# A change to a kernel

A Trainium2 kernel in Tile. Each change is traced through the code before it is run; then its result is given, and at the end why.

## The inputs

From the reference program:

~~~python
D_MODEL = 1024
BATCH = 1
SEQ = 1024
DEPTH = 1
DEC_BATCH = 1
DEC_SEQ = 1024
PAST_LEN = 128
N_META = 16
GRID_W = 64
HEAD_DIM = 64
N_Q_HEADS = 8
N_KV_HEADS = 2
ATTN_WIDTH = N_Q_HEADS * HEAD_DIM
KV_WIDTH = N_KV_HEADS * HEAD_DIM
LRU_WIDTH = D_MODEL - ATTN_WIDTH
LRU_BLOCKS = 8
LRU_BLOCK_W = LRU_WIDTH // LRU_BLOCKS
IN_WIDTH = ATTN_WIDTH + 2 * KV_WIDTH + 2 * LRU_WIDTH
CONV_W = 4
CONV_LEFT = 2
LRU_C = 8.0
ROPE_AXIS_DIM = HEAD_DIM // 2
ROPE_THETA = 10000.0
Q_BLOCK = 128
FFN_HIDDEN = -(-8 * D_MODEL // (3 * 256)) * 256
EPS = 1e-6
kernel_name = "hymba_griffin_axial_gqa_encoder"
_drawn_inputs = setup_inputs
def setup_inputs(seed: int = 0) -> dict:
    key = jax.random.key(seed)
    ks = jax.random.split(key, 24)
    f32 = jnp.float32
    nrm = lambda k, shape, scale: scale * jax.random.normal(k, shape, f32)
    gain = lambda k, shape: 1.0 + 0.02 * jax.random.normal(k, shape, f32)
    u = jax.random.uniform(ks[14], (DEPTH, 2, LRU_WIDTH), f32, minval=0.9, maxval=0.999)
    s = u ** (1.0 / LRU_C)
    lru_lam = jnp.log(s) - jnp.log1p(-s)
    return {
        "x_prompt": jax.random.normal(ks[0], (BATCH, SEQ, D_MODEL), f32),
        "x_sample": jax.random.normal(ks[1], (DEC_BATCH, DEC_SEQ, D_MODEL), f32),
        "meta_tokens": nrm(ks[2], (N_META, D_MODEL), 1.0),
        "norm_mix_g": gain(ks[3], (DEPTH, D_MODEL)),
        "w_in": nrm(ks[4], (DEPTH, D_MODEL, IN_WIDTH), D_MODEL ** -0.5),
        "q_norm_g": gain(ks[5], (DEPTH, HEAD_DIM)),
        "k_norm_g": gain(ks[6], (DEPTH, HEAD_DIM)),
        "conv_w": nrm(ks[7], (DEPTH, CONV_W, LRU_WIDTH), CONV_W ** -0.5),
        "conv_b": nrm(ks[8], (DEPTH, LRU_WIDTH), 0.01),
        "lru_w_a": nrm(ks[9], (DEPTH, 2, LRU_BLOCKS, LRU_BLOCK_W, LRU_BLOCK_W), LRU_BLOCK_W ** -0.5),
        "lru_b_a": nrm(ks[10], (DEPTH, 2, LRU_WIDTH), 0.01),
        "lru_w_x": nrm(ks[11], (DEPTH, 2, LRU_BLOCKS, LRU_BLOCK_W, LRU_BLOCK_W), LRU_BLOCK_W ** -0.5),
        "lru_b_x": nrm(ks[12], (DEPTH, 2, LRU_WIDTH), 0.01),
        "lru_lam": lru_lam,
        "attn_out_g": gain(ks[15], (DEPTH, ATTN_WIDTH)),
        "lru_out_g": gain(ks[16], (DEPTH, LRU_WIDTH)),
        "w_out": nrm(ks[17], (DEPTH, D_MODEL, D_MODEL), D_MODEL ** -0.5),
        "norm_ffn_g": gain(ks[18], (DEPTH, D_MODEL)),
        "w_gate_up": nrm(ks[19], (DEPTH, D_MODEL, 2 * FFN_HIDDEN), D_MODEL ** -0.5),
        "w_down": nrm(ks[20], (DEPTH, FFN_HIDDEN, D_MODEL), FFN_HIDDEN ** -0.5),
        "final_norm_g": gain(ks[21], (D_MODEL,)),
    }
def setup_inputs(seed=0):
    import zlib
    import numpy as np
    out = dict(_drawn_inputs(seed))
    spreads = {}
    factors = {'q_norm_g': 4.66,
     'k_norm_g': 4.675,
     'lru_b_a': 21.95,
     'lru_b_x': 8.0,
     'attn_out_g': 14.993,
     'lru_out_g': 15.025,
     'norm_ffn_g': 5.18,
     'final_norm_g': 7.489}
    for name, (base, spread) in spreads.items():
        noise = np.random.default_rng([zlib.crc32(name.encode()), seed]).standard_normal(out[name].shape)
        drawn = base * np.exp(spread * noise) if base else spread * noise
        out[name] = __import__('jax').numpy.asarray(drawn.astype(out[name].dtype))
    for name, factor in factors.items():
        out[name] = (out[name] * factor).astype(out[name].dtype)
    return out
~~~

## The kernel

This version passes the check below. Parts that the changes do not touch are left out, as marked.

~~~python
from contextlib import ExitStack
import concourse.bass as bass
import concourse.tile as tile
from concourse import mybir
from concourse._compat import with_exitstack
from concourse.masks import make_identity
F32 = mybir.dt.float32
F32R = mybir.dt.float32r
AF = mybir.ActivationFunctionType
ALU = mybir.AluOpType
AX = mybir.AxisListType
PSUM = bass.MemoryType.PSUM
P = 128
D = 1024
KD = D // P
NT = 1024
TT = NT // P
NM = 16
L = NT + NM
HD = 64
NH = 8
NKV = 2
LW = 512
CT = LW // P
HID = 2816
NHT = HID // P
EPS = 1e-6
LRU_C = 8.0
K_AT = 3
TK = 1.1
GELU_A = 0.044715
GELU_S = 0.7978845608028654
NEG = -3.0e38
class Engine:
    COST = {
        "act": lambda op, n, a: 0.06 + n * 0.00087,
        "dve": lambda op, n, a: 0.07 + n * (0.00052 if op in ("tensor_copy", "tensor_scalar", "memset") else 0.00104),
        "pool": lambda op, n, a: 0.10 + n * (0.165 if ALU.pow in a else 0.0012 if op == "tensor_copy" else 0.00225),
        "pe": lambda op, n, a: max(0.107, n * 0.000417),
    }
    def __init__(self, eng, kind, plan):
        self.eng, self.kind, self.plan, self.free = eng, kind, plan, 0.0
    def __getattr__(self, op):
        fn = getattr(self.eng, op)
        if op == "dma_start":
            return fn
        def emit(*args, **kw):
            r = fn(*args, **kw)
            out = kw.get("out", args[0] if args else None)
            n = 1
            for d in out.shape[1:]:
                n *= d
            cost = self.COST[self.kind](op, n, args)
            plan = self.plan
            if self.kind == "pe":
                plan.now += cost
            else:
                other = plan.dep if plan.by is not self else 0.0
                self.free = max(self.free, plan.now, other) + cost
                plan.dep, plan.by = self.free + 0.1, self
                plan.end = max(plan.end, plan.dep)
            return r
        return emit
class Plan:
    def __init__(self):
        self.now = self.dep = self.end = 0.0
        self.by = None
        self.tasks = []
    def spawn(self, g, wait=0.0):
        self.tasks.append([self.now + wait, g])
        return g
    def tick(self, us=0.0):
        self.now += us
        for e in list(self.tasks):
            if e[0] <= self.now + 1e-6:
                self.dep = self.end = 0.0
                self.by = None
                try:
                    wait = next(e[1])
                    e[0] = max(self.now + 0.2, self.end) if wait is None else self.now + wait
                except StopIteration:
                    self.tasks.remove(e)
        self.dep = self.end = 0.0
    def live(self, *gs):
        return any(e[1] is g for e in self.tasks for g in gs)
    def wait_for(self, cond):
        while not cond():
            self.now = max(self.now, min(e[0] for e in self.tasks))
            self.tick()
    def finish(self, *gs):
        self.wait_for(lambda: not self.live(*gs))
    def drain(self):
        while self.tasks:
            self.finish(*[e[1] for e in self.tasks])
@with_exitstack
def hymba_kernel(ctx, tc, ins, outs, dbg=None):
# ... lines 97 to 101 left out
    spawn, tick, live, wait_for, finish, drain = (
        plan.spawn, plan.tick, plan.live, plan.wait_for, plan.finish, plan.drain)
    sb = ctx.enter_context(tc.tile_pool(name="sb", bufs=1))
    ctx.enter_context(tc.manual_schedule())
    def slot(tag, shape, dt=F32, name=None):
        return sb.tile(shape, dt, tag=tag, name=name or tag)
    def fv(ap):
        return ap.bitcast(F32)
    def dump(name, ap):
        if dbg is not None and name in dbg:
            sync.dma_start(out=dbg[name], in_=ap)
    idf = sb.tile([P, P], F32, name="idf")
    make_identity(nc, idf)
    ones2 = sb.tile([P, 2], F32, name="ones2")
    dve.memset(ones2, 1.0)
    onec = ones2[:, 0:1]
    negh = sb.tile([P, TT], F32, name="negh")
    dve.memset(negh, -0.5)
    sm = ctx.enter_context(tc.tile_pool(name="sm", bufs=4))
    ropeC = {n: sb.tile([P, TT, HD], F32, name="ropeC" + n) for n in "qk"}
    ropeS = {n: sb.tile([P, TT, HD], F32, name="ropeS" + n) for n in "qk"}
    gk_b = sb.tile([P, HD], F32, name="gk_b")
    meta_lru = sb.tile([P, CT, NM], F32, name="meta_lru")
    convw = sb.tile([P, CT, 4], F32, name="convw")
    convb = sb.tile([P, CT], F32, name="convb")
    hb_a = sb.tile([P, 2, CT], F32, name="hb_a")
    hb_x = sb.tile([P, 2, CT], F32, name="hb_x")
    c2 = sb.tile([P, 2, CT], F32, name="c2")
    c2n = sb.tile([P, 2, CT], F32, name="c2n")
    c2d = sb.tile([P, 2, CT], F32, name="c2d")
    g_att = sb.tile([P, CT], F32, name="g_att")
    g_lru = sb.tile([P, CT], F32, name="g_lru")
    kmeta = sb.tile([NM, P], F32, name="kmeta")
    vmeta = sb.tile([NM, NKV, P], F32R, name="vmeta")
    def bcast_rows(ap, n=P):
        return ap[None, :].to_broadcast([n, ap.shape[0]])
# ... lines 138 to 162 left out
    def setup_lru():
# ... lines 164 to 176 left out
        dve.tensor_scalar(hb_x, hb_x, 0.5, None, ALU.mult)
        w = lambda i: arena[:, 264 + 8 * i:272 + 8 * i].rearrange("p (d c) -> p d c", d=2)
        ab, e, t, t2, acc, mx = (w(i) for i in range(6))
        dve.scalar_tensor_tensor(ab, lam, -1.0, lam, ALU.mult, ALU.max)
# ... lines 181 to 196 left out
    def rstd(src_ss, n, width, cols=1):
        ms = sm.tile([P, cols], F32, tag=f"ms{cols}", name="ms")
        pool.tensor_scalar(ms[:n], src_ss, 1.0 / width, EPS, ALU.mult, ALU.add)
        r = sm.tile([P, cols], F32, tag=f"rs{cols}", name="rs")
        pool.tensor_tensor(r[:n], ms[:n], negh[:n, :cols], ALU.pow)
        return r
    class WStream:
        def __init__(self, items, lo_eng):
            self.items = items
            self.n_load = 0
            self.n_split = 0
            self.raw = {}
            self.out = {}
            self.lo_eng = lo_eng
        def load(self):
            i = self.n_load
            if i >= len(self.items):
                return
            self.n_load += 1
            raw = slot(f"wr{i % 2}", [P, 4, 256], name="wraw")
            for dst, src in self.items[i]:
                sync.dma_start(out=raw[:, :, dst], in_=src)
            self.raw[i] = raw
        def split(self):
            i = self.n_split
            if i >= len(self.items):
                return
            self.n_split += 1
            raw = self.raw.pop(i)
            hi = slot(f"wh{i % 2}", [P, 4, 256], F32R, name="whi")
            lo = slot(f"wl{i % 2}", [P, 4, 256], F32R, name="wlo")
            act.copy(hi, raw)
            self.lo_eng(i).tensor_tensor(lo, raw, fv(hi), ALU.subtract)
            self.out[i] = (hi, lo)
        def prime(self, n_split=1):
            self.load()
            self.load()
            for _ in range(n_split):
                self.split()
        def take(self, i, ahead=True):
            if ahead:
                while self.n_split < min(i + 2, len(self.items)):
                    self.split()
                    self.load()
            return self.out.pop(i)
    def wcols(w, kh, c0, n):
        return w[kh * 512:(kh + 1) * 512, c0:c0 + n].rearrange("(k p) c -> p k c", p=P)
    def mm3(out, lh, ll, rh, rl, first, last):
        pe.matmul(out, lhsT=lh, rhs=rh, start=first, stop=False)
        pe.matmul(out, lhsT=lh, rhs=rl, start=False, stop=False)
        pe.matmul(out, lhsT=ll, rhs=rh, start=False, stop=last)
    def chain(*gs):
        for g in gs:
            yield from g
    S_Q = [f"s{i}" for i in range(4)]
    S_Z = [f"s{i}" for i in range(4, 8)]
    S_K, S_C, S_CH, S_CL, S_XIN, S_GW, S_GR = (f"s{i}" for i in range(10, 17))
# ... lines 254 to 256 left out
    def norm_task(src, dst, g_b, n):
        ss = sm.tile([P, 1], F32, tag="ss", name="ss")
        act.activation(dst[:n], src[:n], AF.Square, accum_out=ss[:n])
        r = rstd(ss[:n], n, D)
        yield 1.5
        dve.scalar_tensor_tensor(dst[:n], src[:n], r[:n], g_b[:n], ALU.mult, ALU.mult)
    def trans_half(mk, xn, xs, c0, n, hf):
        tp = mk([P, 4, P], "tp")
        for i in range(4):
            k = hf * 4 + i
            pe.transpose(tp[:, i, :n], xn[:n, k * P:(k + 1) * P], idf[:n, :n])
        hi, lo = xs[hf][:, :, c0:c0 + n], xs[2 + hf][:, :, c0:c0 + n]
        act.copy(hi, tp[:, :, :n])
        dve.tensor_tensor(lo, tp[:, :, :n], fv(hi), ALU.subtract)
    class Trunk:
        pass
    def p1_begin(T, b):
        T.x = ins["x"][b]
# ... lines 275 to 281 left out
        for c0 in (512, 256):
            for kh in range(2):
                items.append([(slice(0, 256), wcols(w_in, kh, c0, 256))])
        T.ws = WStream(items, lambda i: pool if 2 <= i < 10 else dve)
        T.xs = [slot(t, [P, 4, L], F32R, name="xs" + t) for t in X4]
        T.g = sm.tile([P, D], F32, tag="rope", name="gmix", bufs=1)
        T.xt = {}
        T.xn = {}
        T.xt_tags = [S_CH, S_CL] + ([S_K] if b == 0 else [])
        T.xn_tags = [S_XIN, S_GW] + (["V"] if b == 0 else [])
        T.nbuf = len(T.xt_tags)
    def xload(T, t):
        T.xt[t] = slot(T.xt_tags[t % T.nbuf], [P, D], name="xt")
        sync.dma_start(out=T.xt[t], in_=T.x[t * P:(t + 1) * P, :])
    def xnorm(T, t):
        T.xn[t] = slot(T.xn_tags[t % T.nbuf], [P, D], name="xn")
        yield from norm_task(T.xt.pop(t), T.xn[t], T.g, P)
        if t + T.nbuf < TT:
            xload(T, t + T.nbuf)
    def xprep(T, mk, gap):
        nx = spawn(xnorm(T, 0))
        for t in range(TT):
            while live(nx):
                yield
            if t + 1 < TT:
                nx = spawn(xnorm(T, t + 1))
            for hf in range(2):
                trans_half(mk, T.xn[t], T.xs, NM + t * P, P, hf)
                yield gap
            T.ready = t + 1
    def p1(T, b):
        T.st = ExitStack()
        ps = T.ps = T.st.enter_context(tc.tile_pool(name="ps", bufs=1, space=PSUM))
        st = ExitStack()
        ps_a = st.enter_context(tc.tile_pool(name="ps_a", bufs=1, space=PSUM))
        T.tset, T.ti = (0, 1, 2), 0
        def bank(tag, shape, name):
            return (ps_a if tag[0] == "a" else ps).tile(shape, F32, tag=tag, name=name)
        def bank_t(shape, name):
            T.ti += 1
            return bank(f"t{T.tset[T.ti % len(T.tset)]}", shape, name)
        T.bank, T.bank_t = bank, bank_t
        ws, xs = T.ws, T.xs
        def xk(k):
            return xs[k // 4][:, k % 4], xs[2 + k // 4][:, k % 4]
        qtok = [slot(S_Q[i], [P, 2, 512], name=f"qtok{i}") for i in range(4)]
        def norm_rope(ps, dst, C, S, nt, H, tags, prev, done):
            n = nt * H * HD
            act.activation(dst, ps, AF.Square)
            ss = sm.tile([P, nt * H], F32, tag=f"ssh{nt * H}", name="ssh")
            dve.tensor_reduce(ss.rearrange("p (t h) -> p t h", t=nt), dst.rearrange("p t (h d) -> p t h d", d=HD),
                              AX.X, ALU.add)
            r = rstd(ss, P, HD, nt * H)
            yield 2.0 + 0.17 * nt * H
            while live(*prev):
                yield
            tmp = slot(tags, [P, D], name="ropet")
            xnn, sq = tmp[:, 0:n], tmp[:, 512:512 + n]
            for t in range(nt):
                dve.tensor_tensor(
                    xnn[:, t * H * HD:(t + 1) * H * HD].rearrange("p (h d) -> p h d", d=HD),
                    ps[:, t, :].rearrange("p (h d) -> p h d", d=HD),
                    r[:, t * H:(t + 1) * H][:, :, None].to_broadcast([P, H, HD]), ALU.mult)
            done.append(1)
            def swapped(eng, bb):
                for t in range(nt):
                    sl = slice(t * H * HD, (t + 1) * H * HD)
                    xv = xnn[:, sl].rearrange("p (h a b c) -> p h a b c", a=2, b=2, c=16)
                    sv = sq[:, sl].rearrange("p (h a b c) -> p h a b c", a=2, b=2, c=16)
                    Sv = S[:, t].rearrange("p (a b c) -> p a b c", a=2, b=2)
                    eng.tensor_tensor(
                        sv[:, :, :, bb, :], xv[:, :, :, 1 - bb, :],
                        Sv[:, :, bb, :][:, None].to_broadcast([P, H, 2, 16]), ALU.mult)
            swapped(dve, 1)
            yield 0.4 * nt
            pool.tensor_tensor(
                dst.rearrange("p t (h d) -> p t h d", d=HD), xnn.rearrange("p (t h d) -> p t h d", t=nt, d=HD),
                C[:, :, None, :].to_broadcast([P, nt, H, HD]), ALU.mult)
            swapped(pool, 0)
            yield 2.4 * n / 512
            dve.tensor_tensor(dst, dst, sq.rearrange("p (t d) -> p t d", t=nt), ALU.add)
        r_tasks, r_done, live_c = [], {}, {}
        def q_post(ps, t, nt, qc, tags):
            yield from norm_rope(ps, qtok[t // 2][:, t % 2:t % 2 + nt, qc * 256:(qc + 1) * 256],
                                 ropeC["q"][:, t:t + nt, :], ropeS["q"][:, t:t + nt, :], nt, 4,
                                 tags[len(r_tasks) % 2], r_tasks[-2:-1], r_done.setdefault((qc, t), []))
        def kv_post(ps, t, nt, tags):
            vs = ps[:, :, 128:256].rearrange("p t (v d) -> p t v d", v=NKV)
            act.copy(vst[:, t:t + nt, :, 0:HD], vs)
            dve.tensor_tensor(vst[:, t:t + nt, :, HD:P], vs, fv(vst[:, t:t + nt, :, 0:HD]), ALU.subtract)
            yield from norm_rope(ps[:, :, 0:128], ktok[:, t:t + nt, :], ropeC["k"][:, t:t + nt, :],
                                 ropeS["k"][:, t:t + nt, :], nt, NKV, tags[len(r_tasks) % 2], r_tasks[-2:-1],
                                 r_done.setdefault((2, t), []))
        def kv_meta_post(kp):
            vs = kp[:, 128:256].rearrange("p (v d) -> p v d", v=NKV)
            act.copy(vmeta[:, :, 0:HD], vs)
            dve.tensor_tensor(vmeta[:, :, HD:P], vs, fv(vmeta[:, :, 0:HD]), ALU.subtract)
            tmp = T.arena[:NM, 7424:7680]
            act.copy(tmp[:, 128:256], kp[:, 0:128])
            act.activation(tmp[:, 0:128], tmp[:, 128:256], AF.Square)
            ss = sm.tile([P, NKV], F32, tag="ssh2", name="ssh")
            dve.tensor_reduce(ss[:NM], tmp[:, 0:128].rearrange("p (h d) -> p h d", d=HD), AX.X, ALU.add)
            r = rstd(ss[:NM], NM, HD, NKV)
            yield 2.0
            for v in range(NKV):
                dve.scalar_tensor_tensor(
                    kmeta[:, v * HD:(v + 1) * HD], tmp[:, 128 + v * HD:128 + (v + 1) * HD],
                    r[:NM, v:v + 1], gk_b[:NM], ALU.mult, ALU.mult)
        def conv_done(ct):
            wait_for(lambda: ct in live_c)
            finish(live_c[ct])
        def tok_half(ps, c0, n, wh, wl, hf, first, last):
            for k in range(4):
                xh, xl = xk(hf * 4 + k)
                mm3(ps, xh[:, c0:c0 + n], xl[:, c0:c0 + n], wh[:, k, :], wl[:, k, :],
                    first and k == 0, last and k == 3)
        def tok_mm(wbase, order, post, ready=None, meta=None, mid=None):
            banks = []
            if meta:
                T.tset = (0, 1)
                mp = bank("t2", [NM, 256], "mp")
            for kh in range(2):
                wh, wl = ws.take(wbase + kh)
                for t in range(TT):
                    i = t // 2
                    if kh == 0 and t % 2 == 0:
                        if ready:
                            ready(order[i])
                        banks.append(bank(order[i], [P, 2, 256], "qp"))
                    tok_half(banks[i][:, t % 2, :], NM + t * P, P, wh, wl, kh,
                             kh == 0 and t % 2 == 0, kh == 1 and t % 2 == 1)
                    if t % 2 == 1 and kh == 1:
                        conv_done(CT - 1)
                        r_tasks.append(spawn(post(banks[i], t - 1)))
                    tick()
                    if mid:
                        mid(kh, t)
                if meta:
                    tok_half(mp, 0, NM, wh, wl, kh, kh == 0, kh == 1)
            if meta:
                r_tasks.append(spawn(meta(mp)))
                T.tset = (0, 1, 2)
        w0, w1 = ws.take(0, False), ws.take(1, False)
        def xm_task():
            xm = slot(S_C, [P, D], name="xm")
            xmn = slot("H", [P, D], name="xmn")
            sync.dma_start(out=xm[:NM], in_=ins["meta_tokens"])
            yield 3.0
            yield from norm_task(xm, xmn, T.g, NM)
            yield 1.5
            for hf in range(2):
                trans_half(bank_t, xmn, xs, 0, NM, hf)
        if b == 0:
            n0, n1 = xnorm(T, 0), xnorm(T, 1)
            for g in (n0, n1, n0, n1):
                next(g, None)
            xm = spawn(xm_task(), 12.0)
            rp, lr = spawn(setup_rope()), spawn(setup_lru())
        for t in range(TT + 1):
            if b == 0 and t + 2 < TT:
                nx = spawn(xnorm(T, t + 2))
            kp = bank(f"d{t % 2}", [P, 1, 256], "qp0")
            for hf in range(2):
                if b == 0 and t < TT:
                    trans_half(bank_t, T.xn[t], xs, NM + t * P, P, hf)
                tick()
                if t:
                    tok_half(kp[:, 0], NM + (t - 1) * P, P, *(w0, w1)[hf], hf, hf == 0, hf == 1)
                tick()
            if t:
                if b == 0:
                    finish(rp)
                r_tasks.append(spawn(q_post(kp, t - 1, 1, 0, S_Z[0:2])))
            if b == 0 and t < TT:
                finish(nx)
        if b == 0:
            finish(xm, lr)
        r0_tasks = list(r_tasks)
        ktok = slot(S_K, [P, TT, P], name="ktok")
        vst = slot("V", [P, TT, NKV, P], F32R, name="vst")
        arena = T.arena = slot("H", [P, 8192], name="arena")
        z = {}
        NB_ = L + NT
        la, lv, lw = (arena[:, i * NB_:(i + 1) * NB_] for i in range(3))
        ltr = [arena[:, 3 * NB_ + 512 * i:3 * NB_ + 512 * (i + 1)] for i in range(2)]
        gwr = slot(S_GR, [P, 4, P], name="gwr")
        pool.memset(gwr, 0.0)
        xin = slot(S_XIN, [P, L + 4], name="xin")
        pool.memset(xin[:, 0:2], 0.0)
        pool.memset(xin[:, L + 2:L + 3], 0.0)
        cs = slot(S_C, [P, L], name="c")
        ch = slot(S_CH, [P, L], F32R, name="ch")
        cl = slot(S_CL, [P, L], F32R, name="cl")
        gwt = slot(S_GW, [P, 2, 4, P], F32R, name="gwt")
        cnt = [0]
        def gw_load(ct):
            for e in range(2):
                for i, nm in enumerate(("lru_w_a", "lru_w_x")):
                    sync.dma_start(
                        out=gwr[e * 64:(e + 1) * 64, 2 * i:2 * i + 2, e * 64:(e + 1) * 64],
                        in_=ins[nm][0, :, 2 * ct + e].rearrange("d i j -> i d j"))
        def gate_task(ct, d, c0, c1):
            n = c1 - c0
            o = c0 if d == 0 else NT + c0
            if n == NM:
                tr = arena[:, 8192 - NM:]
            else:
                tr = ltr[cnt[0] % 2]
                cnt[0] += 1
            a, v, w_ = la[:, o:o + n], lv[:, o:o + n], lw[:, o:o + n]
            for i, (dst, hb) in enumerate(((tr, hb_a), (v, hb_x))):
                gp = bank_t([P, 512], "gp")
                m = 2 * i + d
                mm3(gp[:, :n], gwt[:, 0, m, :], gwt[:, 1, m, :], ch[:, c0:c1], cl[:, c0:c1], True, True)
                act.activation(dst, gp[:, :n], AF.Tanh, scale=0.5, bias=hb[:, d, ct:ct + 1])
            yield 2.0
            act.activation(a, tr, AF.Exp, scale=c2[:, d, ct:ct + 1], bias=c2[:, d, ct:ct + 1])
            act.activation(tr, tr, AF.Tanh, scale=c2n[:, d, ct:ct + 1], bias=c2n[:, d, ct:ct + 1])
            if ct < CT - 1:
                pool.tensor_tensor(w_, a, a, ALU.mult)
            else:
                act.activation(w_, a, AF.Square)
            dve.scalar_tensor_tensor(v, v, 1.0, cs[:, c0:c1], ALU.add, ALU.mult)
            yield 2.4
            dve.scalar_tensor_tensor(w_, w_, 1.0, tr, ALU.add, ALU.mult)
        def conv_task(ct):
            act.copy(gwt[:, 0], gwr)
            pool.tensor_tensor(gwt[:, 1], gwr, fv(gwt[:, 0]), ALU.subtract)
            if ct + 1 < CT:
                gw_load(ct + 1)
            dve.tensor_scalar(cs, xin[:, 0:L], convw[:, ct, 0:1], convb[:, ct:ct + 1], ALU.mult, ALU.add)
            dve.scalar_tensor_tensor(cs, xin[:, 1:1 + L], convw[:, ct, 1:2], cs, ALU.mult, ALU.add)
            yield 1.5
            dve.scalar_tensor_tensor(cs, xin[:, 2:2 + L], convw[:, ct, 2:3], cs, ALU.mult, ALU.add)
            dve.scalar_tensor_tensor(cs, xin[:, 3:3 + L], convw[:, ct, 3:4], cs, ALU.mult, ALU.add)
            yield 2.0
        sf, sr = slice(0, L), slice(L, NB_)
        live_f, live_r, live_g, live_z = {}, {}, {}, {}
        def lru_task(ct):
            while ct and live(*live_g[ct - 1]):
                yield
            live_c[ct] = spawn(conv_task(ct))
            yield
            while live(live_c[ct]):
                yield
            act.copy(ch, cs)
            dve.tensor_tensor(cl, cs, fv(ch), ALU.subtract)
            yield 2.0
            live_g[ct] = []
            for i, (d, c0, c1) in enumerate([(0, 0, NM), (0, NM, NM + 512), (0, NM + 512, L),
                                             (1, NM + 512, L), (1, NM, NM + 512)]):
                if ct and i == 0:
                    while live(live_f[ct - 1]):
                        yield
                if ct and i == 3:
                    while live(live_r[ct - 1]):
                        yield
                while i > 2 and live(live_g[ct][i - 2]):
                    yield
                live_g[ct].append(spawn(gate_task(ct, d, c0, c1)))
                if i:
                    yield 2.4
            while live(*live_g[ct]):
                yield
            yield 0.6
            for sg in (sf, sr):
                act.activation(lw[:, sg], lw[:, sg], AF.Sqrt)
            yield 2.4
            rec = sm.tile([P, NT], F32, tag="rope", name="rec", bufs=1)
            def fwd():
                dve.tensor_tensor(lv[:, sf], lv[:, sf], lw[:, sf], ALU.mult)
                dve.tensor_tensor_scan(lv[:, 0:NM], la[:, 0:NM], lv[:, 0:NM], 0.0, ALU.mult, ALU.add)
                yield 1.2
                dve.tensor_tensor_scan(rec, la[:, NM:L], lv[:, NM:L], lv[:, NM - 1:NM], ALU.mult, ALU.add)
            def rev():
                yield 2.4
                dve.tensor_tensor(lv[:, sr], lv[:, sr], lw[:, sr], ALU.mult)
                yield 1.2
                dve.tensor_tensor_scan(lv[:, sr][:, ::-1], la[:, sr][:, ::-1], lv[:, sr][:, ::-1], 0.0,
                                       ALU.mult, ALU.add)
                yield 2.4
                (pool if ct < CT - 1 else dve).tensor_tensor(rec, rec, lv[:, sr], ALU.add)
            live_f[ct] = spawn(fwd())
            live_r[ct] = spawn(rev())
            yield
            while live(live_f[ct], live_r[ct], *live_z[ct]):
                yield
            yield 2.5
            dve.scalar_tensor_tensor(z[ct], z[ct], 0.25, rec, ALU.mult, ALU.mult)
        def gelu_task(ct, o, r0):
            t = z[ct][:, r0:r0 + 512]
            act.activation(t, o, AF.Square)
            dve.tensor_scalar(t, t, GELU_A, 1.0, ALU.mult, ALU.add)
            dve.tensor_tensor(t, o, t, ALU.mult)
            yield 1.8
            act.activation(t, t, AF.Tanh, scale=GELU_S)
            dve.scalar_tensor_tensor(t, t, 1.0, o, ALU.add, ALU.mult)
        lin_chunks = [(0, 348), (348, 694), (694, L)] if b == 0 else [(NM, NM + 512), (NM + 512, L)]
        def lru_mm(ct, wbase):
            pin = [bank(f"a{i}", [P, 512], "pin") for i in range(len(lin_chunks))]
            pg = [bank(f"d{i}", [P, 512], "pg") for i in range(2)]
            accs = [(pin[i][:, :c1 - c0], 0, c0, c1) for i, (c0, c1) in enumerate(lin_chunks)]
            accs += [(pg[i], 128, NM + 512 * i, NM + 512 * (i + 1)) for i in range(2)]
            for kh in range(2):
                wh, wl = ws.take(wbase + kh)
                for ai, (o, w0, c0, c1) in enumerate(accs):
                    for k in range(4):
                        kk = kh * 4 + k
                        xh, xl = xk(kk)
                        mm3(o, wh[:, k, w0:w0 + P], wl[:, k, w0:w0 + P], xh[:, c0:c1], xl[:, c0:c1],
                            kk == 0, kk == KD - 1)
                        if k == 1:
                            tick()
                    if kh == 1:
                        if ct:
                            conv_done(ct - 1)
                        if w0 == 0:
                            act.copy(xin[:, 2 + c0:2 + c1], o)
                            if ai == 0:
                                if b == 0:
                                    pool.tensor_copy(meta_lru[:, ct, :], xin[:, 2:2 + NM])
                                else:
                                    pool.tensor_copy(xin[:, 2:2 + NM], meta_lru[:, ct, :])
                        else:
                            if ct not in z:
                                finish(*r0_tasks)
                                z[ct] = slot(S_Z[ct], [P, NT], name=f"z{ct}")
                            live_z.setdefault(ct, []).append(spawn(gelu_task(ct, o, c0 - NM)))
                    tick()
        def z_task():
            zw = T.zw = [slot(t, [P, CT, NT], F32R, name="zw") for t in ("XH0", "XL0")]
            zs = T.zs = slot("wl0", [P, NT], name="zs")
            zq = slot("wh0", [P, NT], name="zq")
            for ct in range(CT):
                while live(lru_tasks[ct]):
                    yield
                act.mul(zw[0][:, ct], z[ct], g_lru[:, ct:ct + 1])
                dve.scalar_tensor_tensor(zw[1][:, ct], z[ct], g_lru[:, ct:ct + 1], fv(zw[0][:, ct]),
                                         ALU.mult, ALU.subtract)
                act.activation(zs if ct == 0 else zq, z[ct], AF.Square)
                if ct:
                    pool.tensor_tensor(zs, zs, zq, ALU.add)
                T.n_z = ct + 1
                yield 1.5
            T.h = slot("H", [P, TT, D], name="h")
            for t in range(TT):
                sync.dma_start(out=T.h[:, t, :], in_=T.x[t * P:(t + 1) * P, :])
        def k_prep():
            while live(*kv_tasks) or live(*live_g[CT - 1]):
                yield
            T.kh = kh_ = [slot(t, [P, L], F32R, name="kh") for t in (S_C, S_CH)]
            T.kl = kl_ = [slot(t, [P, L], F32R, name="kl") for t in (S_CL, S_GW)]
            for c0 in (0, 512, 1024):
                n = min(512, L - c0)
                tp = bank_t([P, 512], "ktp")
                if n == 512:
                    for i in range(4):
                        pe.transpose(tp[:, i * P:(i + 1) * P], ktok[:, c0 // P + i, :], idf)
                else:
                    pe.transpose(tp[:, :NM], kmeta, idf[:NM, :NM])
                for v in range(NKV):
                    src = tp[v * HD:(v + 1) * HD, :n]
                    same = slice(v * HD, (v + 1) * HD)
                    other = slice((1 - v) * HD, (2 - v) * HD)
                    act.copy(kh_[v][same, c0:c0 + n], src)
                    act.copy(kh_[v][other, c0:c0 + n], src)
                    dve.tensor_tensor(kl_[v][same, c0:c0 + n], src, fv(kh_[v][same, c0:c0 + n]), ALU.subtract)
                    act.copy(kl_[v][other, c0:c0 + n], fv(kl_[v][same, c0:c0 + n]))
                yield 1.0
        lru_tasks = []
        gw_load(0)
        for ct in range(CT):
            lru_mm(ct, 2 + 2 * ct)
            lru_tasks.append(spawn(lru_task(ct), 1.0))
        T.n_z = 0
        def kv_ready(o):
            if o[0] == "d":
                finish(*live_z[CT - 1][int(o[1]):int(o[1]) + 1])
        def q_ready(o):
            if o == "d1":
                finish(*live_z[CT - 1])
            else:
                wait_for(lambda: r_done.get((2, {"a0": 0, "d0": 2, "a1": 4}[o])))
        def q_mid(kh, t):
            if kh == 0 and t == TT - 1:
                T.z_task = spawn(z_task())
            if kh == 1 and t == K_AT:
                T.k_task = spawn(k_prep())
        tok_mm(10, ("a0", "d0", "a1", "a2"), lambda ps, t: kv_post(ps, t, 2, (S_XIN, S_GR)), kv_ready,
               meta=kv_meta_post if b == 0 else None)
        kv_tasks = list(r_tasks)
        tok_mm(12, ("d1", "d0", "a0", "a1"), lambda ps, t: q_post(ps, t, 2, 1, (S_XIN, S_GR)), q_ready, mid=q_mid)
        finish(T.k_task)
        finish(*r_tasks)
        st.close()
        T.vst, T.qtok = vst, qtok
    def attention(T, b):
        vst, qtok, kh_, kl_ = T.vst, T.qtok, T.kh, T.kl
        bank, bank_t = T.bank, T.bank_t
        T.tset = (0, 1)
        wait_for(lambda: T.n_z >= 3)
        S = T.st.enter_context(tc.tile_pool(name="ps_s", bufs=1, space=PSUM)).tile([P, 3, 512], F32, name="S")
        dve.memset(S[:, 2, 346:348], NEG)
        def out_block(aw, wt, t, c0, n, r, tmp=None):
            op = bank("d1", [P, 512], "op")[:, :n]
            cs_ = slice(c0, c0 + n)
            for ct in range(CT):
                a_h, a_l = aw(ct)
# ... lines 690 to 700 left out
        def wl_raw(ck):
            raw = slot(f"wr{ck % 2}", [P, CT, 256], name="wlraw")
            sync.dma_start(out=raw, in_=w_out[LW:, ck * 256:(ck + 1) * 256].rearrange("(k p) c -> p k c", p=P))
            return raw
        def wl_split(ck, raw):
            hi = slot(("wh1", "s7")[ck % 2], [P, CT, 256], F32R, name="wLh")
            lo = slot(("wl1", "wl0")[ck % 2], [P, CT, 256], F32R, name="wLl")
            act.copy(hi, raw)
            pool.tensor_tensor(lo, raw, fv(hi), ALU.subtract)
            wl_t[ck] = (hi, lo)
        def out_l():
            raws = [wl_raw(0), wl_raw(1)]
            while live(T.z_task):
                yield
            sp = bank("t2", [P, TT, 2], "sp")
            for t in range(TT):
                pe.matmul(sp[:, t, :], lhsT=T.zs[:, t * P:(t + 1) * P], rhs=ones2, start=True, stop=True)
            ssl = sm.tile([P, TT], F32, tag="ssl", name="ssl")
# ... lines 719 to 725 left out
            for ck in range(4):
                hi, lo = wl_t[ck]
                for t in range(TT):
                    yield from out_block(
                        lambda ct: (T.zw[0][:, ct, t * P:(t + 1) * P], T.zw[1][:, ct, t * P:(t + 1) * P]),
                        lambda ct: (hi[:, ct, :], lo[:, ct, :]), t, ck * 256, 256, rl[:, t:t + 1])
                if ck < 2:
                    wl_split(ck + 2, raws[ck])
# ... lines 734 to 741 left out
        T.l_done = False
        def wa_raw(ct):
            raw = slot(f"wr{ct % 2}", [P, D], name="woraw")
            sync.dma_start(out=raw, in_=w_out[ct * P:(ct + 1) * P, :])
            return raw
        def wa_task():
            raws = [wa_raw(0), wa_raw(1)]
            while not T.l_done:
                yield
            wa.extend(slot(t, [P, CT, D], F32R, name="wA") for t in ("XH0", "XL0"))
            for ct in range(CT):
                act.copy(wa[0][:, ct], raws[ct])
                (dve, pool)[ct % 2].tensor_tensor(wa[1][:, ct], raws[ct], fv(wa[0][:, ct]), ALU.subtract)
                if ct + 2 < CT:
                    raws.append(wa_raw(ct + 2))
                yield 2.0
        NSUB = 4 * NH * 2
        later = []
        def qs_prep(qb, pr):
            tp = bank("t2", [P, 256], "qtp")
            for s in range(2):
                pe.transpose(tp[:, s * P:(s + 1) * P], qtok[qb][:, s, pr * P:(pr + 1) * P], idf)
            e, o = qs_t[:, pr % 2, 0, :], qs_t[:, pr % 2, 1, :]
            act.copy(e[0:64], tp[0:64])
            act.copy(o[64:128], tp[64:128])
            later.append(lambda: dve.tensor_tensor(e[64:128], tp[0:64], fv(e[0:64]), ALU.subtract))
            later.append(lambda: dve.tensor_tensor(o[0:64], tp[64:128], fv(o[64:128]), ALU.subtract))
        KC = [(0, 348), (347, 348), (694, 346)]
        p_t = {}
        nm_t = {}
        def scores(j):
            hh, s = (j // 2) % NH, j % 2
            v = hh // 4
            q = qs_t[:, (hh // 2) % 2, hh % 2, s * P:(s + 1) * P]
            for c, (k0, n) in enumerate(KC):
                pe.matmul(S[:, c, :n], lhsT=q, rhs=kh_[v][:, k0:k0 + n], start=True, stop=False)
                pe.matmul(S[:, c, :n], lhsT=q, rhs=kl_[v][:, k0:k0 + n], start=False, stop=True)
        def rowmax(j):
            m3 = sm.tile([P, 4], F32, tag="m3", name="m3")
            for c in range(3):
                dve.tensor_reduce(m3[:, c:c + 1], S[:, c, :347], AX.X, ALU.max)
            dve.tensor_reduce(m3[:, 3:4], m3[:, 0:3], AX.X, ALU.max, negate=True)
            nm_t[j] = m3
        def expo(j):
            nm = nm_t.pop(j)[:, 3:4]
            pt = slot(p_tags[j % 4], [P, 3 * 347], name="pexp")
            ssum = sm.tile([P, 1], F32, tag="ssum", name="ssum")
            act.activation(pt.rearrange("p (a b) -> p a b", a=3), S[:, :, :347], AF.Exp, bias=nm, accum_out=ssum)
            p_t[j] = (pt, ssum)
        def normalise(j):
            pt, ssum = p_t[j]
            r = sm.tile([P, 1], F32, tag="rsum", name="rsum")
            dve.reciprocal(r, ssum)
            pool.tensor_tensor(pt[:, :L], pt[:, :L], r.to_broadcast([P, L]), ALU.mult)
        def p_trans(j, part):
            u = (j // 2) % 2
            pt = p_t[j][0]
            cols = slice((j % 2) * P, (j % 2 + 1) * P)
            tp = bank_t([P, 4, P], "ptp")
            for i in range(4):
                k = part * 4 + i
                pe.transpose(tp[:, i, :], pt[:, k * P:(k + 1) * P], idf)
            ks = slice(part * 4, part * 4 + 4)
            hi, lo = pt_b[u][:, 0, ks, cols], pt_b[u][:, 1, ks, cols]
            act.copy(hi, tp)
            later.append(lambda: dve.tensor_tensor(lo, tp, fv(hi), ALU.subtract))
        def p_trans_meta(hd):
            u = hd % 2
            tp = bank("t2", [NM, 256], "ptmp")
            for s in range(2):
                pe.transpose(tp[:, s * P:(s + 1) * P], p_t.pop(2 * hd + s)[0][:, NT:L], idf)
            act.copy(pt_m[:, u, 0, :], tp)
            later.append(lambda: dve.tensor_tensor(pt_m[:, u, 1, :], tp, fv(pt_m[:, u, 0, :]), ALU.subtract))
        at_t = {}
        def pv(hd):
# ... lines 817 to 819 left out
            if hh == 0:
                at_t[qb] = slot(("wh0", "s0", "s1", "wh0")[qb], [P, CT, 256], name="attnT")
            o = bank("d0", [P, 256], "pvo")
            for k in range(TT):
                for s in range(2):
# ... lines 825 to 836 left out
        def out_a(qb):
# ... lines 838 to 850 left out
            yield
            sp = bank("t2", [P, 2, 2], "spa")
            for s in range(2):
                pe.matmul(sp[:, s, :], lhsT=asq[:, 0, s * P:(s + 1) * P], rhs=ones2, start=True, stop=True)
            ssa = sm.tile([P, 2], F32, tag="ssa", name="ssa")
            dve.tensor_copy(ssa, sp[:, :, 0])
            ra = rstd(ssa, P, LW, 2)
            for s in range(2):
                for hf in range(2):
                    yield from out_block(
                        lambda ct: (ah[:, ct, s * P:(s + 1) * P], al[:, ct, s * P:(s + 1) * P]),
                        lambda ct: (wa[0][:, ct, hf * 512:hf * 512 + 512], wa[1][:, ct, hf * 512:hf * 512 + 512]),
                        qb * 2 + s, hf * 512, 512, ra[:, s:s + 1], oat)
            T.a_done = qb + 1
        T.n_pv = T.a_begun = T.a_done = T.n_x2 = T.n_sub = 0
        def fill():
            yield from out_l()
            while len(wa) == 0 or live(T.wa_task):
                yield
            for qb in range(4):
                while T.n_pv < (qb + 1) * NH:
                    yield
                yield from out_a(qb)
        x2 = T.x2 = []
        X2S = ["s2", "s0", "s1", "s3", S_C, S_GW, S_XIN, S_GR]
        X2_FREE = [lambda: T.a_done > 0, lambda: T.a_begun > 1, lambda: T.a_done > 1 and T.a_begun > 2,
                   lambda: T.a_done > 1 and T.n_sub > 60] + [lambda: T.a_done > 2 and T.n_sub >= NSUB] * 2 + \
                  [lambda: T.a_done > 3] * 2
        def x2norm():
            while T.a_done < 1:
                yield
            g2 = sm.tile([P, D], F32, tag="rope", name="gffn", bufs=1)
# ... lines 883 to 895 left out
        def flush():
            for f in later:
                f()
            later.clear()
        flush()
        for j in range(-1, NSUB + 2):
# ... lines 902 to 906 left out
            flush()
            tick(TK)
            if j == 1:
                pt_b.extend(slot(t, [P, 2, TT, 256], F32R, name="pt") for t in ("XH1", "XL1"))
# ... lines 911 to 913 left out
            if j + 1 < NSUB:
                expo(j + 1)
            tick(TK)
            if j >= 3 and j % 2 == 1:
                pvs = pv((j - 3) // 2)
# ... lines 919 to 927 left out
            T.n_sub = j + 2
            tick(TK)
        for _ in pvs:
            pass
# ... lines 932 to 944 left out
        T.n_early = len(early)
        dump(f"h1{b}", T.h)
        T.st.close()
    def ffn(T, b, nxt):
# ... lines 949 to 951 left out
        ps_g = st.enter_context(tc.tile_pool(name="ps_g", bufs=5, space=PSUM))
        ps_d = st.enter_context(tc.tile_pool(name="ps_d3", bufs=3, space=PSUM))
        ws = T.ws2
        xs = [T.x2s[0], slot("XH0", [P, 4, NT], F32R, name="x2XH0"), T.x2s[1], slot("XL0", [P, 4, NT], F32R, name="x2XL0")]
        def x2t(hf, ts):
            for t in ts:
                wait_for(lambda: T.n_x2 > t)
                trans_half(lambda sh, nm: ps_d.tile(sh, F32, tag="d", name=nm), T.x2[t], xs, t * P, P, hf)
                yield
# ... lines 961 to 975 left out
        def gu(t, side=iter(())):
            accs = [ps_g.tile([P, 512], F32, tag="g", name="gu") for _ in range(4)]
# ... lines 978 to 999 left out
        def down(ts, tmps=None):
            for t in range(TT):
                for hf in range(2):
                    op = ps_d.tile([P, 512], F32, tag="d", name="dn")
# ... lines 1004 to 1016 left out
        def final(t):
            ss = sm.tile([P, 2], F32, tag="ssf", name="ssf")
            for hf in range(2):
                jk = ps_g.tile([P, 512], F32, tag="g", name="jk")
                act.activation(jk, h[:, t, hf * 512:hf * 512 + 512], AF.Square, accum_out=ss[:, hf:hf + 1])
            pool.tensor_tensor(ss[:, 0:1], ss[:, 0:1], ss[:, 1:2], ALU.add)
            r = rstd(ss[:, 0:1], P, D)
            yield 2.5
            dve.scalar_tensor_tensor(h[:, t, :], h[:, t, :], r, gf_b, ALU.mult, ALU.mult)
            sync.dma_start(out=out[t * P:(t + 1) * P, :], in_=h[:, t, :])
# ... lines 1027 to 1049 left out
        if nxt is not None:
# ... lines 1051 to 1057 left out
            spawn(xprep(nxt, lambda sh, nm: ps_g.tile(sh, F32, tag="g", name=nm), 0.8))
# ... lines 1059 to 1064 left out
    def ffn_stream(T):
        wgu = ins["w_gate_up"][0]
        items = []
        for t in range(NHT):
            for kh in range(2):
# ... lines 1070 to 1072 left out
                ])
        T.ws2 = WStream(items, lambda i: pool if i % 2 else dve)
        T.ws2.load()
        T.ws2.load()
        T.ws2.split()
    trunks = [Trunk(), Trunk()]
    for T in trunks:
        T.ffn_begin = lambda T=T: ffn_stream(T)
    T = trunks[0]
    p1_begin(T, 0)
# ... lines 1083 to 1096 left out
_INS = ['meta_tokens', 'norm_mix_g', 'w_in', 'q_norm_g', 'k_norm_g', 'conv_w', 'conv_b',
        'lru_w_a', 'lru_b_a', 'lru_w_x', 'lru_b_x', 'lru_lam', 'attn_out_g', 'lru_out_g', 'w_out',
        'norm_ffn_g', 'w_gate_up', 'w_down', 'final_norm_g']
def rope_tables():
    import numpy as np
    freqs = 10000.0 ** (-np.arange(0, 32, 2, dtype=np.float64) / 32.0)
    t = np.arange(NT)
    row = (t // 64)[:, None] * freqs
    col = (t % 64)[:, None] * freqs
    c = np.concatenate([np.cos(row), np.cos(row), np.cos(col), np.cos(col)], axis=1)
    s = np.concatenate([-np.sin(row), np.sin(row), -np.sin(col), np.sin(col)], axis=1)
    return np.stack([c, s]).astype(np.float32)
def build(inputs, dbg_shapes=None):
    import numpy as np
    import concourse.bacc as bacc
    nc = bacc.Bacc("TRN2", target_bir_lowering=False, num_devices=1)
    arrays, ins = {}, {}
    def put(name, a):
        a = np.ascontiguousarray(a)
        arrays[name] = a
        return nc.dram_tensor(name, a.shape, mybir.dt.from_np(a.dtype), kind="ExternalInput").ap()
    xs = [put("in_x_prompt", inputs["x_prompt"]), put("in_x_sample", inputs["x_sample"])]
    ins["x"] = [a[0] for a in xs]
    for n in _INS:
        ins[n] = put("in_" + n, inputs[n])
    ins["rope"] = put("in_rope", rope_tables())
    outs = [nc.dram_tensor(f"out_{i}", (1, NT, D), F32, kind="ExternalOutput").ap()[0] for i in range(2)]
    dbg = {n: nc.dram_tensor(n, s, F32, kind="ExternalOutput").ap() for n, s in (dbg_shapes or {}).items()}
    with tile.TileContext(nc) as tc:
        hymba_kernel(tc, ins, outs, dbg)
    return nc, arrays
def kernel(**inputs):
    from concourse.bass_utils import run_bass_kernel_spmd
    nc, arrays = build(inputs)
    r = run_bass_kernel_spmd(nc, [arrays], core_ids=[0])
    return tuple(r.results[0][f"out_{i}"] for i in range(2))
~~~

## The check

Each version is built for the chip and then run in the instruction-level simulator with its race detector on. The run must end, and the outputs must be finite and agree with the reference within bounds. A version can fail by a data race, a semaphore race, a deadlock, NaN or inf, wrong values, a read of memory that it has not written, or a refusal by the build. The simulator fills memory that was never written with NaN and refuses most reads of bytes that still belong to an earlier tile. Tile gives a tile its slot at its first write; tiles of one tag take their slots in the order in which the code first writes them, while other ready work may be reordered; a deadlock over slots is found when the kernel is built. The race detector takes semaphore waits and drains, with what follows from them, as order. Queue order serves between TensorE's matmuls and transposes, except in the row-tile case below; on another engine it does not order a compute instruction's write after an earlier compute instruction's read, whatever the distance. It also counts as data races, when nothing orders them, two engines on one PSUM bank and 32-partition quadrant, reads included; two matmuls from different row tiles of one tiling mode into one bank and quadrant; and two Pool instructions in which different Q7 cores both read or both write the same 16 partitions, the cores being counted from each operand's start partition. A wait on an engine's compute instruction covers its earlier compute instructions. Most reads of SBUF or PSUM bytes last written under another tensor's name are refused, padding included.

## Change 1, to the kernel above

~~~diff
--- before.py
+++ after.py
@@ -27,7 +27,7 @@
 EPS = 1e-6
 LRU_C = 8.0
 K_AT = 3
-TK = 1.1
+TK = 0.0
 GELU_A = 0.044715
 GELU_S = 0.7978845608028654
 NEG = -3.0e38
@@ -332,7 +332,7 @@
             dve.tensor_reduce(ss.rearrange("p (t h) -> p t h", t=nt), dst.rearrange("p t (h d) -> p t h d", d=HD),
                               AX.X, ALU.add)
             r = rstd(ss, P, HD, nt * H)
-            yield 2.0 + 0.17 * nt * H
+            yield
             while live(*prev):
                 yield
             tmp = slot(tags, [P, D], name="ropet")
@@ -353,12 +353,12 @@
                         sv[:, :, :, bb, :], xv[:, :, :, 1 - bb, :],
                         Sv[:, :, bb, :][:, None].to_broadcast([P, H, 2, 16]), ALU.mult)
             swapped(dve, 1)
-            yield 0.4 * nt
+            yield
             pool.tensor_tensor(
                 dst.rearrange("p t (h d) -> p t h d", d=HD), xnn.rearrange("p (t h d) -> p t h d", t=nt, d=HD),
                 C[:, :, None, :].to_broadcast([P, nt, H, HD]), ALU.mult)
             swapped(pool, 0)
-            yield 2.4 * n / 512
+            yield
             dve.tensor_tensor(dst, dst, sq.rearrange("p (t d) -> p t d", t=nt), ALU.add)
         r_tasks, r_done, live_c = [], {}, {}
         def q_post(ps, t, nt, qc, tags):
@@ -379,10 +379,11 @@
             tmp = T.arena[:NM, 7424:7680]
             act.copy(tmp[:, 128:256], kp[:, 0:128])
             act.activation(tmp[:, 0:128], tmp[:, 128:256], AF.Square)
+            T.tset = (0, 1, 2)
             ss = sm.tile([P, NKV], F32, tag="ssh2", name="ssh")
             dve.tensor_reduce(ss[:NM], tmp[:, 0:128].rearrange("p (h d) -> p h d", d=HD), AX.X, ALU.add)
             r = rstd(ss[:NM], NM, HD, NKV)
-            yield 2.0
+            yield
             for v in range(NKV):
                 dve.scalar_tensor_tensor(
                     kmeta[:, v * HD:(v + 1) * HD], tmp[:, 128 + v * HD:128 + (v + 1) * HD],
@@ -420,7 +421,6 @@
                     tok_half(mp, 0, NM, wh, wl, kh, kh == 0, kh == 1)
             if meta:
                 r_tasks.append(spawn(meta(mp)))
-                T.tset = (0, 1, 2)
         w0, w1 = ws.take(0, False), ws.take(1, False)
         def xm_task():
             xm = slot(S_C, [P, D], name="xm")
@@ -440,7 +440,10 @@
         for t in range(TT + 1):
             if b == 0 and t + 2 < TT:
                 nx = spawn(xnorm(T, t + 2))
-            kp = bank(f"d{t % 2}", [P, 1, 256], "qp0")
+            if t > 2:
+                wait_for(lambda: r_done.get((0, t - 3)))
+            if t:
+                kp = bank(f"d{t % 2}", [P, 1, 256], "qp0")
             for hf in range(2):
                 if b == 0 and t < TT:
                     trans_half(bank_t, T.xn[t], xs, NM + t * P, P, hf)
@@ -494,7 +497,7 @@
                 m = 2 * i + d
                 mm3(gp[:, :n], gwt[:, 0, m, :], gwt[:, 1, m, :], ch[:, c0:c1], cl[:, c0:c1], True, True)
                 act.activation(dst, gp[:, :n], AF.Tanh, scale=0.5, bias=hb[:, d, ct:ct + 1])
-            yield 2.0
+            yield
             act.activation(a, tr, AF.Exp, scale=c2[:, d, ct:ct + 1], bias=c2[:, d, ct:ct + 1])
             act.activation(tr, tr, AF.Tanh, scale=c2n[:, d, ct:ct + 1], bias=c2n[:, d, ct:ct + 1])
             if ct < CT - 1:
@@ -502,7 +505,7 @@
             else:
                 act.activation(w_, a, AF.Square)
             dve.scalar_tensor_tensor(v, v, 1.0, cs[:, c0:c1], ALU.add, ALU.mult)
-            yield 2.4
+            yield
             dve.scalar_tensor_tensor(w_, w_, 1.0, tr, ALU.add, ALU.mult)
         def conv_task(ct):
             act.copy(gwt[:, 0], gwr)
@@ -511,10 +514,10 @@
                 gw_load(ct + 1)
             dve.tensor_scalar(cs, xin[:, 0:L], convw[:, ct, 0:1], convb[:, ct:ct + 1], ALU.mult, ALU.add)
             dve.scalar_tensor_tensor(cs, xin[:, 1:1 + L], convw[:, ct, 1:2], cs, ALU.mult, ALU.add)
-            yield 1.5
+            yield
             dve.scalar_tensor_tensor(cs, xin[:, 2:2 + L], convw[:, ct, 2:3], cs, ALU.mult, ALU.add)
             dve.scalar_tensor_tensor(cs, xin[:, 3:3 + L], convw[:, ct, 3:4], cs, ALU.mult, ALU.add)
-            yield 2.0
+            yield
         sf, sr = slice(0, L), slice(L, NB_)
         live_f, live_r, live_g, live_z = {}, {}, {}, {}
         def lru_task(ct):
@@ -526,7 +529,7 @@
                 yield
             act.copy(ch, cs)
             dve.tensor_tensor(cl, cs, fv(ch), ALU.subtract)
-            yield 2.0
+            yield
             live_g[ct] = []
             for i, (d, c0, c1) in enumerate([(0, 0, NM), (0, NM, NM + 512), (0, NM + 512, L),
                                              (1, NM + 512, L), (1, NM, NM + 512)]):
@@ -540,40 +543,40 @@
                     yield
                 live_g[ct].append(spawn(gate_task(ct, d, c0, c1)))
                 if i:
-                    yield 2.4
+                    yield
             while live(*live_g[ct]):
                 yield
-            yield 0.6
+            yield
             for sg in (sf, sr):
                 act.activation(lw[:, sg], lw[:, sg], AF.Sqrt)
-            yield 2.4
+            yield
             rec = sm.tile([P, NT], F32, tag="rope", name="rec", bufs=1)
             def fwd():
                 dve.tensor_tensor(lv[:, sf], lv[:, sf], lw[:, sf], ALU.mult)
                 dve.tensor_tensor_scan(lv[:, 0:NM], la[:, 0:NM], lv[:, 0:NM], 0.0, ALU.mult, ALU.add)
-                yield 1.2
+                yield
                 dve.tensor_tensor_scan(rec, la[:, NM:L], lv[:, NM:L], lv[:, NM - 1:NM], ALU.mult, ALU.add)
             def rev():
-                yield 2.4
+                yield
                 dve.tensor_tensor(lv[:, sr], lv[:, sr], lw[:, sr], ALU.mult)
-                yield 1.2
+                yield
                 dve.tensor_tensor_scan(lv[:, sr][:, ::-1], la[:, sr][:, ::-1], lv[:, sr][:, ::-1], 0.0,
                                        ALU.mult, ALU.add)
-                yield 2.4
+                yield
                 (pool if ct < CT - 1 else dve).tensor_tensor(rec, rec, lv[:, sr], ALU.add)
             live_f[ct] = spawn(fwd())
             live_r[ct] = spawn(rev())
             yield
             while live(live_f[ct], live_r[ct], *live_z[ct]):
                 yield
-            yield 2.5
+            yield
             dve.scalar_tensor_tensor(z[ct], z[ct], 0.25, rec, ALU.mult, ALU.mult)
         def gelu_task(ct, o, r0):
             t = z[ct][:, r0:r0 + 512]
             act.activation(t, o, AF.Square)
             dve.tensor_scalar(t, t, GELU_A, 1.0, ALU.mult, ALU.add)
             dve.tensor_tensor(t, o, t, ALU.mult)
-            yield 1.8
+            yield
             act.activation(t, t, AF.Tanh, scale=GELU_S)
             dve.scalar_tensor_tensor(t, t, 1.0, o, ALU.add, ALU.mult)
         lin_chunks = [(0, 348), (348, 694), (694, L)] if b == 0 else [(NM, NM + 512), (NM + 512, L)]
@@ -622,7 +625,7 @@
                 if ct:
                     pool.tensor_tensor(zs, zs, zq, ALU.add)
                 T.n_z = ct + 1
-                yield 1.5
+                yield
             T.h = slot("H", [P, TT, D], name="h")
             for t in range(TT):
                 sync.dma_start(out=T.h[:, t, :], in_=T.x[t * P:(t + 1) * P, :])
@@ -647,7 +650,7 @@
                     act.copy(kh_[v][other, c0:c0 + n], src)
                     dve.tensor_tensor(kl_[v][same, c0:c0 + n], src, fv(kh_[v][same, c0:c0 + n]), ALU.subtract)
                     act.copy(kl_[v][other, c0:c0 + n], fv(kl_[v][same, c0:c0 + n]))
-                yield 1.0
+                yield
         lru_tasks = []
         gw_load(0)
         for ct in range(CT):
~~~

### Trace

1. Hunks in order.
   - `TK` 1.1 to 0.0: the amount passed to `tick` in `attention`.
   - `norm_rope`: three numeric yields become bare (tags s4/s5, s14/s16; banks d0, d1, a0-a2).
   - `kv_meta_post`: gains `T.tset = (0, 1, 2)`; its yield is bare.
   - `tok_mm`: loses the same assignment (bank t2).
   - Opening q loop: a `wait_for` on `r_done`, and `kp` only when `t` is nonzero (banks d0, d1).
   - `gate_task`, `conv_task`, `lru_task`, `fwd`, `rev`, `gelu_task`, `z_task`, `k_prep`: bare yields (arena, cs, ch, cl, gwt, rec, z, t-banks, d-banks).
   No operand, shape or tile size changes.

2. Meaning of a bare yield. `e[0] = max(self.now + 0.2, self.end)`: the task resumes when its own emitted work is estimated to be done. This changes only emission order under `manual_schedule`. Tile supplies the semaphores for the resulting order. The hazards are a later tile of a tag first written before an earlier tile's last access is emitted (deadlock), and a shared buffer overwritten too early in emission order (wrong values).

3. Opening loop. Trip t=0: `kp` is unbound, but `tok_half` and `q_post` are both under `if t`, so it is not read. Trip 1 uses d1, trip 2 d0, trip 3 d1 again. Trip 1 spawned `q_post(kp, 0, ...)`, key (0, 0); trip 3 waits on (0, 3-3). Trip 8 waits on (0, 5), from trip 6, also d0. `done.append(1)` stands after the Square and the `xnn` multiplies, the last reads of `ps`. A missing key gives None and an empty list is false, so the wait is real. The awaited task is live, so `min` has an element. Closed.

4. Does `prev` still name the right task? `r_tasks[-2:-1]` is evaluated at the generator's first step, which comes at a tick before the next append. The predecessor chain means the tile two back in the same tag is finished. `rs4` has 4 buffers: the new wait holds at most three unfinished q tasks; kv adds four after `finish(*r0_tasks)`. It fits.

5. Bank t2. `mp` is accumulated while `T.tset` is (0, 1). Before, the set widened at spawn, ahead of the reads in `kv_meta_post`. Now it widens after `act.copy(vmeta...)`, the subtract, and `act.copy(tmp[:, 128:256], kp[:, 0:128])`, which are all the reads of `kp`. `attention` sets (0, 1) only after `finish(*r_tasks)`, so the late assignment cannot overwrite it. For b=1 no meta task exists and the set stays (0, 1, 2) until attention. Closed.

6. Is `live_f[ct - 1]` set before `lru_task(ct)` reads it? After the gates die, `lru_task(ct-1)` needs three steps: leave the loop, Sqrt, spawn. `lru_task(ct)` spawns conv, waits about three conv steps, copies `ch`, yields, then reads the key. The Sqrts cost about 2 us; the four conv passes and the ch/cl pair cost about 6 us. The ch copy is emitted on act behind the Sqrts. The key exists.

7. Could `live_g[ct-1]` look finished while only partly filled? Gate 3 waits for `live_r[ct-2]` and gate 1. Gates 0 to 2 are now spawned 0.2 us apart, and their act and DVE work lasts about 5 us. `rev(ct-2)` starts before conv(ct-1) ends, with about 5 to 6 us of work. Also, `lru_task(ct)` is spawned only after `lru_mm(ct)`, about 8.5 us past `conv_done(ct-1)`. An empty interval seen by that task is unlikely, though it rests on the estimates.

8. Arena halves. Gate 0 waits for `live_f[ct-1]`, gate 3 for `live_r[ct-1]`. Big gates alternate `ltr[0]`, `ltr[1]`; gate 3 waits for gate 1 and gate 4 for gate 2. `rec` has one buffer: its last read is the z product two short steps after `live_r` dies, while the next `rec` needs gates 3 and 4 and the Sqrts first. Ordered.

9. Do gelu's reads of d0/d1 come before the next `lru_mm` writes them? Gelu(ct,0) starts after accumulator 3 of kh=1. The next d0 write follows accumulator 4 (2.6 us) and accumulators 0-2 (1.7 us each): 7.8 us. For b=1 that is 2.6 plus two of 2.6, again 7.8. Gelu's first step is about 1.6 us plus backlog. At most three gates are live, putting about 3 us on act, plus a weight split of 1 us, so resumption lands near 6 us. It holds, with little slack. After ct=3 `kv_ready` and `q_ready` use `finish`.

10. S_XIN across kv6 and the first later q. For b=0 the meta task sits between them, so `prev` is meta, not kv6: list length 12 gives index 0 and length 14 gives index 0, both S_XIN. Kv6 is spawned 12.8 us before that q, and `q_ready("a0")`, mapped to 0, then `q_ready("a1")`, mapped to 4, forces kv4 past its bank reads by t=6 of kh=0. That leaves about 5 us of PE time plus q's own first step for two kv4 steps and three kv6 steps, roughly 4 us plus backlog. It closes by time, not by a line.

11. `k_prep`. It starts at kh=1, t=3 and waits for kv tasks and `live_g[3]`; conv(3) is forced done by `conv_done(CT - 1)` at least 23 us earlier, and five gates take about 12 us. S_C, S_CH, S_CL and S_GW are free. Its ktp banks are read inline.

12. `TK = 0`. PE costs still move `now`; `wait_for` jumps to the next task time. `wait_for(n_z >= 3)` leaves z's fourth step; attnT takes wh0 from zq at its first write, at j=4, about 11 us of PE time later, against about 6 us for that step. The x2 slots have explicit `X2_FREE` conditions, `out_l` waits for `T.z_task`, and `fill` waits for `wa_task`. Parts of the loop and its tail, out_block, out_a and x2norm are left out; whether an unseen loop depends on a nonzero tick is not shown.

13. Weighing. Races are covered because Tile derives semaphores from whatever order is emitted; no engine, bank or operand rule is newly touched. The remaining risk is a slot deadlock found by the build, at d0/d1 under gelu or S_XIN after kv6, a build loop that never advances, or wrong values if the estimates of step 7 fail. The riskiest new access is the reuse of d0/d1 in the opening loop, closed by `wait_for(lambda: r_done.get((0, t - 3)))`; the t2 reuse is closed by the moved `T.tset`. The forecast is a pass, with moderate confidence.

Verdict before the run: it passes the check (chance of passing: 73 in 100).

### Result

The version passed the check.

## Why change 1 passed

A near version deadlocked:

~~~text
DeadlockException: Deadlock detected!
Tile h_2347 (needed by I-2348, InstDMACopy from kernel.py::631) is waiting for a slot of tag 'H' of pool 'sb' (bufs=1); all of that tag's slots are held by arena_694.
Tile gp_1963 (needed by I-1964, InstMatmult from kernel.py::48) is waiting for a slot of tag 't2' of pool 'ps' (bufs=1); all of that tag's slots are held by mp_1590.
If the tiles on a line above must be live at the same time, raise bufs= for their tag or give some of them another tag.
  line 1133, in kernel: nc, arrays = build(inputs)
  line 1128, in build: with tile.TileContext(nc) as tc:
~~~

From that version to this one:

~~~diff
--- before.py
+++ after.py
@@ -380,4 +380,5 @@
             act.copy(tmp[:, 128:256], kp[:, 0:128])
             act.activation(tmp[:, 0:128], tmp[:, 128:256], AF.Square)
+            T.tset = (0, 1, 2)
             ss = sm.tile([P, NKV], F32, tag="ssh2", name="ssh")
             dve.tensor_reduce(ss[:NM], tmp[:, 0:128].rearrange("p (h d) -> p h d", d=HD), AX.X, ALU.add)
@@ -421,5 +422,4 @@
             if meta:
                 r_tasks.append(spawn(meta(mp)))
-                T.tset = (0, 1, 2)
         w0, w1 = ws.take(0, False), ws.take(1, False)
         def xm_task():
~~~

The change turns timed yields into bare ones, which moves tasks to other ticks. The tightest place is bank t2. `mp = bank("t2", [NM, 256], "mp")` holds it for the meta tokens while `T.tset = (0, 1)` keeps `bank_t` off it.

`spawn(meta(mp))` emits nothing. The first step of `kv_meta_post` runs at a later `tick()`, and tasks earlier in `plan.tasks` go first.

In the near version the set widened straight after the spawn. A gate task, likely one of the last LRU block, could then take t2 before any read of `mp` was emitted. Its matmul waits for the slot of mp_1590. The ACT copies that would free that slot likely stand behind the gate's own Tanh on ACT, which needs that matmul. The message names gp_1963 and mp_1590; that ACT link is inferred. h_2347 waiting on arena_694 likely follows, since the gates and the meta task use the arena.

Here `T.tset = (0, 1, 2)` runs inside `kv_meta_post`, after all three reads of `kp`, so any later `gp` on t2 is emitted behind them. `finish(*r_tasks)` keeps it ahead of attention's `T.tset = (0, 1)`.

The starting kernel had the early assignment too; its timed yields likely kept a gate out of that window. The deciding rule, a slot given at first write and freed after its accesses, comes from the check's text and the message.

On a chip. No chip run of this version is shown, and a pass in the simulator leaves that open.

The trace in hindsight. The forecast was right. Step 5 decided it: it found that the set now widens after all reads of `kp`, which is the line that differs in the near version. It did not name the competing gate.

Step 10 is false in "Kv6 is spawned 12.8 us before that q": with the meta half for b=0 it is 1 + 8 + 2 = 11 halves of about 1.28 us, about 14.1 us. Step 7 is false in "Gates 0 to 2 are now spawned 0.2 us apart": gates 0 and 1 are spawned in one step, because of `if i:`.

The pass settles the doubts left to estimates in steps 7, 9 and 10 for this build only. Step 12 rested partly on left-out lines.

To carry over. When a change alters when generator tasks resume, check that each flag that releases a single-slot PSUM tag is set after the old tile's last read is emitted, not where the reading task is merely spawned.
